# A change to a kernel

A Trainium2 kernel in raw Bass. Each change is traced through the code before it is run; then its result is given, and at the end why.

## The inputs

From the reference program:

~~~python
D_MODEL = 1024
BATCH = 1
SEQ = 256
DEPTH = 1
HEAD_DIM = 128
HEADS_PER_GROUP = 4
DILATED_GROUPS = ((128, 1), (512, 4), (2048, 16))
N_GROUPS = 3
N_ATTN_HEADS = N_GROUPS * HEADS_PER_GROUP
ATTN_QKV_WIDTH = N_ATTN_HEADS * HEAD_DIM
ATTN_OUT_WIDTH = HEADS_PER_GROUP * HEAD_DIM
BAND_BLOCK = 128
LRU_WIDTH = D_MODEL
LRU_HEADS = 4
LRU_HEAD_DIM = LRU_WIDTH // LRU_HEADS
CONV_WIDTH = 4
LRU_C = 8.0
D_FF = 2816
REL_BUCKETS = 32
REL_MAX_DISTANCE = 2048
NORM_EPS = 1e-6
N_BRANCHES = 2
W_IN_COLS = 3 * ATTN_QKV_WIDTH + 2 * LRU_WIDTH + N_BRANCHES * D_MODEL
GRID_W = 64
CTX_LEN = 256
MIX_WIDTH = D_MODEL
RWKV_WIDTH = MIX_WIDTH // 2
HEAD_SIZE = 64
RWKV_HEADS = RWKV_WIDTH // HEAD_SIZE
FNET_WIDTH = MIX_WIDTH - RWKV_WIDTH
FNET_GROUPS = 8
FNET_GROUP_W = FNET_WIDTH // FNET_GROUPS
DECAY_LORA = 64
ICLR_LORA = 64
GATE_LORA = 128
N_DIR = 2
SHIFT_WIDTH = 3 * RWKV_WIDTH + N_DIR * (DECAY_LORA + ICLR_LORA + GATE_LORA)
IN_WIDTH = SHIFT_WIDTH + FNET_WIDTH
TOP_K = 4
def setup_inputs(seed=0):
    out = dict(first_inputs(seed))
    for name, value in second_inputs(seed + 1).items():
        if name != "x":
            out[name + "_2"] = value
    return out
def setup_inputs(seed=0):
    import zlib
    import numpy as np
    out = dict(_drawn_inputs(seed))
    spreads = {}
    factors = {'lru_b_x': 8.0,
     'lru_b_a': 8.0,
     'ffn2_norm_post': 3.153,
     'b_ada_2': 3.713,
     'w2_decay_2': 8.0,
     'a0_2': 3.046,
     'a2_iclr_2': 3.723,
     'r_k_2': 6.254,
     'k_k_2': 3.706,
     'k_a_2': 3.397,
     'gn_g_2': 8.0,
     'gn_b_2': 32.005,
     'b_fno_2': 26.88,
     'b_router_2': 26.603,
     'b1_2': 27.597,
     'b2_2': 8.0,
     'ln2_b_2': 2.806,
     'ln1_b_2': 2.717}
    for name, (base, spread) in spreads.items():
        noise = np.random.default_rng([zlib.crc32(name.encode()), seed]).standard_normal(out[name].shape)
        drawn = base * np.exp(spread * noise) if base else spread * noise
        out[name] = __import__('jax').numpy.asarray(drawn.astype(out[name].dtype))
    for name, factor in factors.items():
        out[name] = (out[name] * factor).astype(out[name].dtype)
    return out
~~~

## The kernel

This version passes the check below. Parts that the changes do not touch are left out, as marked.

~~~python
import math
from contextlib import ExitStack
import concourse.bass as bass
from concourse import mybir
import numpy as np
F32 = mybir.dt.float32
I32 = mybir.dt.int32
U32 = mybir.dt.uint32
ALU = mybir.AluOpType
ACT = mybir.ActivationFunctionType
AX = mybir.AxisListType.X
P = 128
D = 1024
KD = D // P
S = 256
TT = S // P
# ... lines 17 to 20 left out
NHD = NG * HG
DILATION = (1, 4, 16)
BAND = 128
EXT = 384
# ... lines 25 to 30 left out
NE = 32
TOPK = 4
BS = 128
# ... lines 34 to 40 left out
DEEP = 2.0 ** 0.25
LIMIT = 7.0
RMS_EPS, LN_EPS, GN_EPS = 1e-6, 1e-5, 64e-5
# ... lines 44 to 67 left out
BLOCKS = expert_blocks()
NBLK = len(BLOCKS)
CAPACITY = [HALF] * 2 + [BS] * NBIG + [HALF] * (NE - 2 - NBIG)
assert sorted(r for b in BLOCKS for r in b) == list(range(NE))
W1_AT, W2_AT, MTOT = [], [], 0
# ... lines 73 to 79 left out
def shape_constants():
# ... lines 81 to 84 left out
    cols = {}
# ... lines 86 to 89 left out
        before = (r < c) if d == 0 else (r > c)
# ... lines 91 to 95 left out
        before = (ic < jc) if d == 0 else (ic > jc)
        cols[f"pair{d}"] = np.concatenate([before, before | (ic == jc)], 1)
        after = (ic > jc) if d == 0 else (ic < jc)
# ... lines 99 to 104 left out
    ang = 2 * np.pi * np.outer(k, k) / HN
    z = np.zeros((HN, HN))
    blk = lambda m: np.block([[m, z], [z, m]])
    cols["dft_c"] = np.concatenate([blk(np.cos(ang)), blk(np.sin(ang))], 1) / np.sqrt(HN)
    t = np.arange(S)
    ang = 2 * np.pi * ((np.outer(t, t)) % S) / S
    for tt in range(TT):
        cols[f"dft_t{tt}"] = np.cos(ang[tt * P:(tt + 1) * P]) / np.sqrt(S)
        cols[f"dft_s{tt}"] = -np.sin(ang[tt * P:(tt + 1) * P]) / np.sqrt(S)
    cols["earlier"] = r < c
    cols["ones"] = np.ones((P, P))
    cols["slots"] = np.tile(np.arange(3 * BS)[None], (P, 1))
    e = np.arange(NE)
    key = (NE - 1 - e) + (e < 2) * 65536.0
# ... lines 119 to 124 stand in the diff
        names[n] = (at, a.shape[1])
        at += a.shape[1]
    blob = np.concatenate([np.asarray(a, np.float64) for a in cols.values()], 1).astype(f)
    return names, blob
def bias_constants():
    buckets, far = 32, 2048
    dist = 255 - np.arange(EXT)
    half = buckets // 2
    nf = np.maximum(dist, 1).astype(np.float32)
    large = half + (np.log(nf / half) / math.log(far / half) * (buckets - half)).astype(np.int32)
    bucket = np.where(dist < half, dist, np.minimum(large, buckets - 1))
    hot = np.zeros((buckets, NG, EXT), np.float32)
    mask = np.full((1, NG, EXT), NEG, np.float32)
# ... lines 138 to 154 left out
    _n += _rows
NCOLS = _n
assert NCOLS <= 2 * P
SHARED = {
# ... lines 159 to 172 stand in the diff
    "pool_1": (("ctx_shift", 10),),
}
EVENT = {}
for _sem, _events in SHARED.items():
# ... lines 177 to 180 left out
def build(nc, x, out):
    with ExitStack() as ctx:
        table = {}
        counted = {}
        def sems(name):
            name = EVENT.get(name, (name, 0))[0]
            if name not in table:
                table[name] = ctx.enter_context(nc.semaphore(name))
            return table[name]
        def up(name):
            shared, base = EVENT.get(name, (name, 0))
            counted[name] = counted.get(name, 0) + 1
            if shared != name:
                counted[shared] = counted.get(shared, 0) + 1
                assert counted[shared] == base + counted[name], name
            return sems(name), 1
        def at(name, n):
            return sems(name), n + EVENT.get(name, (name, 0))[1]
        def now(name):
            return at(name, counted[name])
# ... lines 201 to 206 left out
        cols = sb("cols", [P, NCOLS])
        stat = sb("stat", [P, 64])
        arena = sb("arena", [P, AW])
        ps = ctx.enter_context(nc.psum_tensor("ps", [P, 8, 512], F32))
        shear = nc.dram_tensor("shear", [NHD, P, EXT], F32, kind="Internal")
        def k_(name, lo=0, n=None, rows=P):
            pos, w = CONST_AT[name]
            return const[0:rows, pos + lo:pos + lo + (w if n is None else n)]
# ... lines 215 to 246 left out
        w2d, a2i, g2g, w0b, a0b, kkb, kab, gngb, gnbb, rkb, modT, cs, cmu, shifted = area(
# ... lines 248 to 261 left out
        rowb, tmpx, h2 = area(arena, [[P, 4, D], [P, TT, D], [P, TT, D]], 0, 8192)
# ... lines 263 to 270 left out
        idx, cnt, ids = idx.bitcast(U32), cnt.bitcast(I32), ids.bitcast(I32)
        glu, sig, lin = area(arena, [[P, D], [P, D], [P, D]], 0, 3072)
        xsT, actT = area(arena, [[P, KD, BS], [P, KD, BS]], 4096, 6144)
        ys, act_ = area(arena, [[P, D], [P, D]], 9216, 11264)
        sel, selg, selT = area(arena, [[P, TT, BS], [P, TT, BS], [P, 3, S]], 11264, 13312)
        rke, gwe, pcol = area(arena, [[P, TT], [P, TT], [P, 1]], 12544, 13312)
        def banks(b, n=1):
            return ps[:, b:b + n, :].rearrange("p a b -> p (a b)")
# ... lines 279 to 318 left out
        def send(e, n):
# ... lines 320 to 326 left out
            for dst, src in loads[n]:
                e.dma_start(dst, src).then_inc(sems(f"w_landed{n % RING}"), 16)
# ... lines 329 to 334 left out
        def norm_stats_act(a, tag, src, after):
            for tt in range(TT):
                a.wait_ge(*at(*after(tt)))
                a.activation(sq[:, :], src(tt), ACT.Square, scale=1.0 / 32, accum_out=stat[:, tt:tt + 1]).then_inc(*up("norm_ss"))
                a.wait_ge(*now("norm_ss"))
            a.wait_ge(*at("norm_ms", nth(NORMS, tag, 1, 1)))
            a.activation(stat[:, 4:6], stat[:, 2:4], ACT.Sqrt).then_inc(*up("norm_root"))
        def norm_stats_dve(d, tag, eps=RMS_EPS):
            d.wait_ge(*at("norm_ss", nth(NORMS, tag, TT, TT)))
            d.tensor_scalar_add(stat[:, 2:4], stat[:, 0:2], eps).then_inc(*up("norm_ms"))
            d.wait_ge(*now("norm_ms"))
            d.wait_ge(*at("norm_root", nth(NORMS, tag, 1, 1)))
            d.reciprocal(stat[:, 6:8], stat[:, 4:6]).then_inc(*up("dve_own"))
# ... lines 348 to 350 left out
        def pre_dve(d, tag, gain):
            norm_stats_dve(d, tag)
            for tt in range(TT):
                d.tensor_scalar(xn[:, tt, :], h[:, tt, :], stat[:, 6 + tt:7 + tt], None, ALU.mult).then_inc(*up("xn"))
                d.wait_ge(*now("xn"))
            for b in range(4):
                tt, k0 = b // 2, 4 * (b % 2)
                d.wait_ge(*at("xn_tp", nth(PRES, tag, 4, b + 1)))
                d.tensor_tensor(uT[:, k0:k0 + 4, tt * P:(tt + 1) * P], ps[:, b, :].rearrange("p (a b) -> p a b", b=P),
                                         col(gain, k0, 4).unsqueeze(2).to_broadcast([P, 4, P]), ALU.mult).then_inc(*up("uT"))
# ... lines 361 to 413 left out
        def post_dve(d, tag, factor):
            norm_stats_dve(d, tag)
            d.wait_ge(*at("post_in", 16 * POSTS.index(tag) + 16))
            for tt in range(TT):
                d.scalar_tensor_tensor(xn[:, tt, :], banks(4 + 2 * tt, 2), stat[:, 6 + tt:7 + tt], post[:, :], ALU.mult, ALU.mult).then_inc(*up("post_free"))
# ... lines 419 to 423 left out
        def proj_pe(pe, tag, n, tiles, i0, freed, kt=KD, src=None, width=S, lo=0):
            landed(pe, n)
            src = uT if src is None else src
# ... lines 427 to 449 left out
        def setup_pe(pe):
# ... lines 451 to 454 left out
            pe.transpose(ps[:, 0, P:P + 48], rows[0:48, 1, :], k_("ident", 0, 48, 48)).then_inc(*up("cols_tp"))
# ... lines 456 to 462 left out
        def setup_dve(d):
            d.wait_ge(*at("cols_tp", 1))
            d.tensor_copy(cols[:, P:NCOLS], ps[:, 0, P:NCOLS]).then_inc(*up("cols"))
            d.tensor_copy(cols[:, 0:ROWS_A], ps[:, 0, 0:ROWS_A]).then_inc(*up("cols"))
            d.wait_ge(*now("cols"))
# ... lines 468 to 473 left out
        def setup_pool(p):
# ... lines 475 to 478 left out
            src = bass.AP(shear, P - 1, [[EXT - 1, P], [P * EXT, NHD], [1, S]])
            p.dma_start(bias[:, :, :], src).then_inc(sems("bias_in"), 16)
# ... lines 481 to 661 left out
        def rec_dve(d):
            z, y, y2, acc, m8 = (stat[:, 24 + 8 * i:32 + 8 * i] for i in range(5))
            d.wait_ge(*at("sp_exp", 1))
            d.tensor_scalar_add(y, z, 2.0).then_inc(*up("dve_own"))
# ... lines 666 to 668 left out
            d.tensor_tensor(y, y, z, ALU.mult).then_inc(*up("dve_own"))
            d.wait_ge(*now("dve_own"))
            d.tensor_tensor(y2, y, y, ALU.mult).then_inc(*up("dve_own"))
# ... lines 672 to 675 left out
                d.tensor_tensor(acc, acc, y2, ALU.mult).then_inc(*up("dve_own"))
                d.wait_ge(*now("dve_own"))
                d.tensor_scalar_add(acc, acc, 1.0 / c).then_inc(*up("dve_own"))
                d.wait_ge(*now("dve_own"))
            d.tensor_tensor(acc, acc, y, ALU.mult).then_inc(*up("dve_own"))
# ... lines 681 to 683 left out
            d.scalar_tensor_tensor(acc, acc, 2.0, m8, ALU.mult, ALU.add).then_inc(*up("dve_own"))
# ... lines 685 to 698 left out
                    d.scalar_tensor_tensor(xc[:, j, :], xr[:, j, i:i + S], cw[i], xc[:, j, :], ALU.mult, ALU.add).then_inc(*up("dve_own"))
# ... lines 700 to 713 left out
            d.tensor_scalar_add(xc[:, :, :], lb[:, :, :], 1.0).then_inc(*up("dve_own"))
# ... lines 715 to 724 left out
            d.tensor_tensor(lt[:, :, :], lt[:, :, :], xc[:, :, :], ALU.mult).then_inc(*up("dve_own"))
            d.wait_ge(*now("dve_own"))
            for j in range(LH):
                d.tensor_tensor_scan(lb[:, j, :], la[:, j, :], lt[:, j, :], 0.0, ALU.mult, ALU.add).then_inc(*up("dve_own"))
# ... lines 729 to 733 left out
                d.tensor_tensor(gates[:, 8 + t[1], :], ps[:, t[1] % 4, 0:S], gates[:, 8 + t[1], :], ALU.mult).then_inc(*up("dve_own"))
# ... lines 735 to 767 left out
        def ln_dve(d, nth_ln, src, dst, gain, shift, s0=32):
            n = len(src)
            mv, rs = stat[:, s0:s0 + 2 * n], stat[:, s0 + 2 * n:s0 + 3 * n]
            part = stat[:, s0 + 3 * n:s0 + 3 * n + 12]
            for i in range(n):
                for half in range(2):
                    d.bn_stats(part[:, 6 * half:6 * half + 6], src[i][:, half * 512:(half + 1) * 512]).then_inc(*up("dve_own"))
                    d.wait_ge(*now("dve_own"))
                d.bn_aggr(mv[:, 2 * i:2 * i + 2], part).then_inc(*up("dve_own"))
                d.wait_ge(*now("dve_own"))
            d.tensor_scalar_add(rs, mv[:, 1:2 * n:2], LN_EPS).then_inc(*up("ln_var"))
            d.wait_ge(*now("ln_var"))
            d.wait_ge(*at("ln_root", nth_ln))
            d.reciprocal(rs, rs).then_inc(*up("dve_own"))
            d.wait_ge(*now("dve_own"))
            for i in range(n):
                d.tensor_scalar(dst[i], src[i], mv[:, 2 * i:2 * i + 1], rs[:, i:i + 1], ALU.subtract, ALU.mult).then_inc(*up("dve_own"))
                d.wait_ge(*now("dve_own"))
                d.tensor_tensor(dst[i], dst[i], gain, ALU.mult).then_inc(*up("dve_own"))
                d.wait_ge(*now("dve_own"))
                d.tensor_tensor(dst[i], dst[i], shift, ALU.add).then_inc(*up("ln_x"))
                d.wait_ge(*now("ln_x"))
        def ln_act(a, nth_ln, n, s0=32):
            rs = stat[:, s0 + 2 * n:s0 + 3 * n]
            a.wait_ge(*at("ln_var", nth_ln))
            a.activation(rs, rs, ACT.Sqrt).then_inc(*up("ln_root"))
# ... lines 794 to 841 left out
        def in2_pe(pe):
            for q in range(8):
# ... lines 844 to 847 left out
                src = ctxt if which == 0 else h
# ... lines 849 to 932 left out
                    d.tensor_tensor(dst, dst, src, ALU.add).then_inc(*up("dve_own"))
# ... lines 934 to 1053 left out
            d.tensor_tensor(kk, tokv(sec, tl, 1), kkb, ALU.mult).then_inc(*up("dve_own"))
            d.wait_ge(*now("dve_own"))
            d.tensor_tensor(y1, kk, kk, ALU.mult).then_inc(*up("dve_own"))
# ... lines 1057 to 1060 left out
            d.tensor_scalar(stat[:, 16:32], stat[:, 16:32], 1e-12, 2.0, ALU.max, ALU.mult).then_inc(*up("dve_own"))
# ... lines 1062 to 1100 left out
        def turn_pe(pe, v, names):
            row = {"A": (2, AXs[v % 2][:, 0, :], "A"), "B": (3, Bt, "R" if lat(v) else "K"), "K": (0, Kt, "P"), "R": (1, Rt, "C")}
            for name in names:
                b, src, read = row[name]
# ... lines 1105 to 1318 left out
        def sums_end_act(a, v):
# ... lines 1320 to 1325 left out
            a.activation(pcs[q], ps[:, 1, 0:2 * HP].rearrange("p (q c) -> p q c", c=2), ACT.Exp, bias=k_("base_all")).then_inc(*up("ex"))
        def turn_act(a, v, names):
            q = v % 2
            col_ = {"A": (2, AR[q][:, 0, :, :]), "B": (3, BT), "K": (0, KT), "R": (1, AR[q][:, 1, :, :])}
            for name in names:
                b, dst = col_[name]
                a.wait_ge(*at("row_tp", nth_row(v, name)))
                a.activation(dst, ps[:, b, :].rearrange("p (q n) -> p q n", n=P), ACT.Copy).then_inc(*up("col"))
        def known_act(a, v):
            a.wait_ge(*at("X_mm", v + 1))
            a.activation(AXs[v % 2][:, 1, :], ps[:, 2, :], ACT.Copy).then_inc(*up("X"))
        def level_act(a, v, l):
            for g in range(2):
                a.wait_ge(*at("Z_mm", 2 * (NL * v + l) + g + 1))
                a.activation(Zs[:, HP * g:HP * (g + 1), :], ps[:, 4 + g, 0:HP * HN].rearrange("p (q n) -> p q n", n=HN), ACT.Copy).then_inc(*up("Z"))
        def solve_act(a, v):
            for g in range(2):
                a.wait_ge(*at("WU_mm", 2 * v + g + 1))
                a.activation(WU[:, HP * g:HP * (g + 1), :], ps[:, g, :].rearrange("p (q n) -> p q n", n=P), ACT.Copy).then_inc(*up("WU"))
        def step_act(a, v, i):
# ... lines 1346 to 1348 left out
            a.activation(state[:, dr, :, :], ps[:, 2 + c, HP * HN:2 * HP * HN].rearrange("p (q n) -> p q n", n=HN), ACT.Copy).then_inc(*up("S"))
# ... lines 1350 to 1352 left out
        def norm_root_act(a, v):
            a.wait_ge(*at("gn_var", v - 3))
            a.activation(stat[:, 48:56], stat[:, 40:48], ACT.Sqrt).then_inc(*up("gn_root"))
# ... lines 1356 to 1403 left out
        def rwkv_pool(p):
            for v in range(NV):
                p.wait_ge(*at("Mb", 2 * v + 2))
                for l in range(NL):
# ... lines 1408 to 1410 left out
                    p.tensor_tensor(ME[:, (n % 2) * RH:(n % 2 + 1) * RH, :], MbT[v % 2][:, 0, :, :],
                                    k_(f"lev{LEVELS[l]}").unsqueeze(1).to_broadcast([P, RH, HN]), ALU.mult).then_inc(*up("ME"))
# ... lines 1413 to 1422 left out
            d.scalar_tensor_tensor(kd[v % 2], av, -1.0, kab, ALU.add, ALU.mult).then_inc(*up("dve_own"))
# ... lines 1424 to 1445 left out
            d.tensor_tensor(bb, bb, rem, ALU.mult).then_inc(*up("dve_own"))
            d.tensor_tensor(rem, kd[v % 2], rem, ALU.mult).then_inc(*up("rem_rows"))
        def masks_dve(d, v):
# ... lines 1449 to 1459 left out
            d.tensor_tensor(TI[q][:, 0, :, :].rearrange("p (b q) n -> p b q n", b=2), halves(2, 0).rearrange("p b (q n) -> p b q n", n=HN),
                            k_(f"first{dr}").unsqueeze(1).unsqueeze(1).to_broadcast([P, 2, HP, HN]), ALU.mult).then_inc(*up("dve_own"))
            d.wait_ge(*now("Mb"))
            d.tensor_tensor(TI[q][:, 1, :, :], MbT[q][:, 0, :, :], k_("lev1").unsqueeze(1).to_broadcast(every), ALU.mult).then_inc(*up("dve_own"))
            d.wait_ge(*now("dve_own"))
            d.tensor_tensor(TI[q], TI[q], id64.unsqueeze(1).unsqueeze(1).to_broadcast([P, 2, RH, HN]), ALU.add).then_inc(*up("T0"))
# ... lines 1466 to 1479 left out
        def decayed_dve(d, v):
            d.tensor_tensor(dec.rearrange("p (c q) n -> p c q n", c=2), id64.unsqueeze(1).unsqueeze(1).to_broadcast([P, 2, HP, HN]),
                            pcs[v % 2].rearrange("p q c -> p c q").unsqueeze(3).to_broadcast([P, 2, HP, HN]), ALU.mult).then_inc(*up("dve_own"))
# ... lines 1483 to 1500 left out
            d.tensor_tensor(o, tokv(sec, tl, 0), kd[v % 2], ALU.mult).then_inc(*up("dve_own"))
# ... lines 1502 to 1507 left out
            d.tensor_reduce(b8, heads(o), AX, ALU.add).then_inc(*up("dve_own"))
            d.wait_ge(*now("dve_own"))
            d.tensor_tensor(heads(o), heads(tokv(sec, tl, 2)), wide8(b8), ALU.mult).then_inc(*up("dve_own"))
        def centre_dve(d, v):
# ... lines 1512 to 1514 left out
            d.tensor_reduce(s4, yv, AX, ALU.add).then_inc(*up("dve_own"))
            d.wait_ge(*now("dve_own"))
            d.tensor_scalar_mul(s8, s8, 1.0 / HN).then_inc(*up("dve_own"))
            d.wait_ge(*now("dve_own"))
            d.tensor_tensor(y0.rearrange("p (q b n) -> p q b n", b=2, n=HN), yv, s4.unsqueeze(3).to_broadcast([P, HP, 2, HN]),
                            ALU.subtract).then_inc(*up("y_in"))
        def spread_dve(d, v):
            d.wait_ge(*at("gn_sq", v - 3))
            d.tensor_reduce(m8, heads(y1), AX, ALU.add).then_inc(*up("dve_own"))
            d.wait_ge(*now("dve_own"))
            d.tensor_scalar(m8, m8, 1.0 / HN, GN_EPS, ALU.mult, ALU.add).then_inc(*up("gn_var"))
        def norm_dve(d, v):
# ... lines 1527 to 1529 left out
            d.reciprocal(r8, r8).then_inc(*up("dve_own"))
# ... lines 1531 to 1550 left out
            d.tensor_scalar_mul(kab, kab, 0.5).then_inc(*up("dve_own"))
# ... lines 1552 to 1613 left out
        def load3_pool(p):
            e = p
            def get(dst, src, name="moe_const"):
                e.dma_start(dst, src).then_inc(sems(name), 16)
# ... lines 1618 to 1630 left out
        def mid_pe(pe):
            mm, tr = pe.matmul, pe.transpose
# ... lines 1633 to 1637 left out
            for i, t0 in enumerate(ROWS):
# ... lines 1639 to 1641 left out
                elif i >= 2:
                    pe.wait_ge(*at("rowb", i - 1))
# ... lines 1644 to 1648 left out
            for b in range(4):
                tt, k0 = b // 2, 4 * (b % 2)
                pe.wait_ge(*at("h2", tt + 1))
                if b == 0:
                    pe.wait_ge(*at("rowb", 4))
# ... lines 1654 to 1677 left out
            pe.wait_ge(*at("perm", 1))
            mm(ps[0:1, 4, 0:NE], k_("expert", 0, 1, NE), perm[0:NE, :], start=True, stop=True)
            mm(ps[0:1, 4, NE:2 * NE], ccol[0:NE, :], perm[0:NE, :], start=True, stop=True).then_inc(*up("ids_mm"))
# ... lines 1681 to 1683 left out
            ins.then_inc(*up("rk_tp"))
            pe.wait_ge(*at("GT", 1))
            pe.wait_ge(*at("rkT", 1))
            for tt in range(TT):
# ... lines 1688 to 1697 stand in the diff
                a.wait_ge(*at("rw_tp", tt + 1))
                act(catT[:, 0:4, tt * P:(tt + 1) * P], ps[:, tt, :].rearrange("p (a b) -> p a b", b=P), ACT.Copy).then_inc(*up("catT"))
            for i in range(4):
                a.wait_ge(*at("row_mm", i + 1))
                act(rowb[:, i, :], banks((2, 0)[i % 2], 2), ACT.Copy).then_inc(*up("rowb"))
            ln_act(a, 2, 2)
            for tt in range(TT):
                a.wait_ge(*at("top", tt + 1))
                act(ek[:, tt, 0:TOPK], top[:, tt, 0:TOPK], ACT.Exp, bias=stat[:, 16 + tt:17 + tt], accum_out=stat[:, 18 + tt:19 + tt]).then_inc(*up("ek"))
                a.wait_ge(*now("ek"))
        def mid_dve(d):
            tt_, stt, ts = d.tensor_tensor, d.scalar_tensor_tensor, d.tensor_scalar
            d.wait_ge(*at("w_used", N_OUT2 + 3))
            d.wait_ge(*at("rowb", 4))
            for tt in range(TT):
                tt_(tmpx[:, tt, :], banks(4 + 2 * tt, 2), rowb[:, 0, :], ALU.mult).then_inc(*up("dve_own"))
                d.wait_ge(*now("dve_own"))
                stt(tmpx[:, tt, :], h[:, tt, :], DEEP, tmpx[:, tt, :], ALU.mult, ALU.add).then_inc(*up("dve_own"))
# ... lines 1716 to 1718 left out
            for tt in range(TT):
                tt_(h2[:, tt, :], h[:, tt, :], rowb[:, 1, :], ALU.mult).then_inc(*up("dve_own"))
                d.wait_ge(*now("dve_own"))
                tt_(h2[:, tt, :], h2[:, tt, :], rowb[:, 2, :], ALU.add).then_inc(*up("h2"))
# ... lines 1723 to 1730 left out
            for tt in range(TT):
                d.wait_ge(*at("logits", tt + 1))
                tt_(lg[:, tt, :], ps[:, 4 + tt, 0:NE], brb, ALU.add).then_inc(*up("dve_own"))
# ... lines 1734 to 1738 left out
                d.tensor_scalar_mul(stat[:, 16 + tt:17 + tt], top[:, tt, 0:1], -1.0).then_inc(*up("top"))
                d.wait_ge(*now("top"))
                d.tensor_copy(idxf[:, tt, :], idx[:, tt, :]).then_inc(*up("dve_own"))
# ... lines 1742 to 1744 left out
                for k in range(1, TOPK):
                    stt(mask[:, tt, :], count32, idxf[:, tt, k:k + 1], mask[:, tt, :], ALU.is_equal, ALU.add).then_inc(*up("mask" if k == TOPK - 1 else "dve_own"))
                    d.wait_ge(*now("mask" if k == TOPK - 1 else "dve_own"))
                d.wait_ge(*at("ek", tt + 1))
                d.reciprocal(stat[:, 20 + tt:21 + tt], stat[:, 18 + tt:19 + tt]).then_inc(*up("dve_own"))
                d.wait_ge(*now("dve_own"))
                ts(ek[:, tt, 0:TOPK], ek[:, tt, 0:TOPK], stat[:, 20 + tt:21 + tt], None, ALU.mult).then_inc(*up("dve_own"))
# ... lines 1752 to 1754 left out
                for k in range(1, TOPK):
                    ts(hot32, count32, idxf[:, tt, k:k + 1], ek[:, tt, k:k + 1], ALU.is_equal, ALU.mult).then_inc(*up("dve_own"))
                    d.wait_ge(*now("dve_own"))
                    tt_(gw[:, tt, :], gw[:, tt, :], hot32, ALU.add).then_inc(*up("gw" if k == TOPK - 1 else "dve_own"))
                    d.wait_ge(*now("gw" if k == TOPK - 1 else "dve_own"))
            d.tensor_copy(mask4.rearrange("p t (r e) -> p t r e", e=NE), mask.unsqueeze(2).to_broadcast([P, TT, 4, NE])).then_inc(*up("mask4"))
            d.wait_ge(*at("rank_mm", 1))
            stt(keys, ps[:, 6, 2 * NE:3 * NE], float(NE), k_("key_row"), ALU.mult, ALU.add).then_inc(*up("dve_own"))
            d.tensor_copy(ccol, ps[:, 6, 3 * NE:3 * NE + 1]).then_inc(*up("dve_own"))
            d.wait_ge(*now("dve_own"))
            stt(rank, ccol, float(NE), k_("key_col"), ALU.mult, ALU.add).then_inc(*up("dve_own"))
# ... lines 1766 to 1768 left out
            d.tensor_reduce(rank, keys, AX, ALU.add).then_inc(*up("dve_own"))
            d.wait_ge(*now("dve_own"))
            ts(perm, count32, rank, None, ALU.is_equal).then_inc(*up("perm"))
            for tt in range(TT):
                stt(rk[:, tt, :], ps[:, 6, tt * NE:(tt + 1) * NE], 1.0, mask[:, tt, :], ALU.add, ALU.mult).then_inc(*up("dve_own"))
# ... lines 1774 to 1776 left out
            tt_(keys[0:1, :], ps[0:1, 4, NE:2 * NE], k_("room", 0, NE, 1), ALU.add).then_inc(*up("dve_own"))
            d.wait_ge(*now("dve_own"))
            d.tensor_reduce(stat[0:1, 61:62], keys[0:1, :], AX, ALU.max).then_inc(*up("dve_own"))
            d.wait_ge(*now("dve_own"))
            d.tensor_copy(ids[0:1, :], ps[0:1, 4, 0:NE])
            d.tensor_copy(cnt[0:1, NE:NE + 1], stat[0:1, 61:62])
            d.tensor_copy(cnt[0:1, 0:NE], keys[0:1, :]).then_inc(*up("cnt"))
            d.wait_ge(*at("gw_tp", 1))
            d.tensor_copy(GT, ps[0:NE, 7, 0:S]).then_inc(*up("GT"))
            d.wait_ge(*at("rk_tp", 1))
            d.tensor_copy(rkT, ps[0:NE, 5, 0:S]).then_inc(*up("rkT"))
            d.wait_ge(*now("ranked"))
            select(d, 0, rk, gw)
            d.wait_ge(*at("sorted_mm", 1))
# ... lines 1791 to 1800 stand in the diff
        def w1_load(e, n, expert, k):
            e.dma_start(chunk(n), x["w1_2"][0, expert, k * P:(k + 1) * P, :].rearrange("a p n -> p (a n)")).then_inc(sems(f"m_landed{n % MC}"), 16)
        def w2_load(e, n, expert, c):
            e.dma_start(chunk(n).rearrange("p (j n) -> p j n", j=2),
                        x["w2_2"][0, expert, 2 * c * P:2 * (c + 1) * P, :].rearrange("a (j p) n -> p (a j) n", p=P)).then_inc(sems(f"m_landed{n % MC}"), 16)
        def moe_sync(e, turns):
            expert = {0: slice(0, 1), 1: slice(1, 2)}
            def room(n):
# ... lines 1809 to 1812 left out
                else:
                    e.wait_ge(*at("m_used", n - MC + 1))
            for s in range(NBLK + 1):
                if s < NBLK:
                    blk = BLOCKS[s]
                    if s == 1:
                        e.wait_ge(*at("cnt", 1))
# ... lines 1820 to 1822 left out
                    for k in range(KD):
                        for a, r in enumerate(blk):
                            n = W1_AT[s] + k * len(blk) + a
                            room(n)
                            w1_load(e, n, expert[r], k)
                if s:
                    blk = BLOCKS[s - 1]
                    for c in range(KD // 2):
                        for a, r in enumerate(blk):
                            n = W2_AT[s - 1] + c * len(blk) + a
                            room(n)
                            w2_load(e, n, expert[r], c)
            def more(i, b, n):
                e.wait_ge(*at("m_used", n + MTOT))
                one = bass.ds(e.value_load(ids[0:1, bass.ds(i, 1)], min_val=0, max_val=NE - 1), 1)
                for k in range(KD):
# ... lines 1839 to 1845 stand in the diff
            pe.wait_ge(*at(f"m_landed{n}", turn * 16 + 16 * (MTOT // MC + 1)))
        def gather_pe(pe):
            for k in range(KD):
                for tt in range(TT):
                    ins = pe.matmul(banks(6, 2)[:, k * BS:(k + 1) * BS], h2[:, tt, k * P:(k + 1) * P], sel[:, tt, :], start=(tt == 0), stop=(tt == 1))
# ... lines 1851 to 1855 left out
        def bias_up_pe(pe, columns):
            w = P // len(columns)
            for q in range(4):
                rows_ = slice(q * NE, (q + 1) * NE)
                for a, c in enumerate(columns):
                    pe.matmul(ps[a * w:(a + 1) * w, q, :], c[rows_, :].to_broadcast([NE, w]), b1q[rows_, :], start=True, stop=False)
# ... lines 1862 to 1869 left out
        def down_pe(pe, w, c, at_):
            for j in range(2):
                for nh in range(2):
                    for a in range(w):
                        n = P // w
                        lo = j * D + nh * 512
                        ins = pe.matmul(ps[a * n:(a + 1) * n, 4 + nh, :], actT[:, 2 * c + j, a * n:(a + 1) * n], chunk(at_ + a)[:, lo:lo + 512],
                                        start=(c == 0 and j == 0), stop=(c == KD // 2 - 1 and j == 1))
                        if j == 1 and nh == 1:
                            yield ins
        def act_tp_pe(pe):
# ... lines 1881 to 1892 stand in the diff
                    with e.Fori(1, 3) as b:
                        with e.If(c > b * BS):
                            n = e.snap(turns)
                            body(i, b, n)
                            e.reg_add(turns, turns, 1)
        def moe_pe(pe, turns):
            def fetch(s):
                pe.wait_ge(*at("sel", s + 1))
                if s >= 3:
                    pe.wait_ge(*at("acc", 2 * (s - 3) + 2))
                select_tp_pe(pe)
                gather_pe(pe)
            def first(s):
                w = len(BLOCKS[s])
# ... lines 1907 to 1915 stand in the diff
                    for ins in up_pe(pe, w, k, W1_AT[s] + k * w):
                        ins.then_inc(*up("m_used"))
            def second(s):
                w = len(BLOCKS[s])
                pe.wait_ge(*at("actT", s + 1))
                if s + 2 < NBLK:
                    pe.wait_ge(*at("selT", s + 3))
                elif s:
                    pe.wait_ge(*at("acc", 2 * (s - 1) + 1))
                for c in range(KD // 2):
                    for a in range(w):
                        moe_landed(pe, W2_AT[s] + c * w + a)
                    for ins in down_pe(pe, w, c, W2_AT[s] + c * w):
                        ins.then_inc(*up("m_used"))
            pe.wait_ge(*at("sorted", 1))
            fetch(0)
            for s in range(NBLK + 1):
                if s < NBLK:
                    first(s)
                if s + 1 < NBLK:
# ... lines 1936 to 1938 left out
                if s < NBLK:
                    pe.wait_ge(*at("act", s + 1))
                    if s + 1 < NBLK:
                        pe.wait_ge(*at("xs", s + 2))
                    elif s > 1:
# ... lines 1944 to 1956 stand in the diff
                select_tp_pe(pe)
                gather_pe(pe)
                pe.wait_ge(*at("xs", n + (NBLK + 1)))
                pe.wait_ge(*at("selT", n + (NBLK + 1)))
                bias_up_pe(pe, [pcol])
# ... lines 1962 to 1966 left out
                pe.wait_ge(*at("act", n + (NBLK + 1)))
                act_tp_pe(pe)
                pe.wait_ge(*at("actT", n + (NBLK + 1)))
                for c in range(KD // 2):
                    more_landed(pe, KD + c, n)
# ... lines 1972 to 1982 stand in the diff
            def fetch(to):
                act(selT[:, to, :], ps[:, 4, 0:S], ACT.Copy).then_inc(sems("selT"), 1)
            a.wait_ge(*at("sel_tp", 1))
            fetch(0)
            a.wait_ge(*at("gathered", 1))
            act(xsT[:, :, :], xs_bank, ACT.Copy).then_inc(sems("xs"), 1)
            for s in range(NBLK + 1):
                if s + 1 < NBLK:
                    a.wait_ge(*at("sel_tp", s + 2))
                    fetch((s + 1) % 3)
                if s < NBLK:
                    a.wait_ge(*at("glu", s + 1))
                    act(sig, glu, ACT.Sigmoid, scale=1.702).then_inc(sems("sig"), 1)
# ... lines 1996 to 2004 stand in the diff
                a.wait_ge(*at("gathered", n + (NBLK + 1)))
# ... lines 2006 to 2014 stand in the diff
            first = k_("slots", 0, n)
            for tt in range(TT):
                for a, r in enumerate(BLOCKS[s]):
                    d.tensor_scalar(sel[:, tt, a * n:(a + 1) * n], first, ranks[:, tt, r:r + 1], None, ALU.is_equal)
# ... lines 2019 to 2021 left out
        def moe_dve(d, turns):
            ts, stt, tt_ = d.tensor_scalar, d.scalar_tensor_tensor, d.tensor_tensor
            hidden_in = banks(0, 4)
            def hidden(n):
                ts(glu, hidden_in[:, 0:2 * D:2], LIMIT, None, ALU.min).then_inc(sems("glu"), 1)
                ts(lin, hidden_in[:, 1:2 * D:2], LIMIT, -LIMIT, ALU.min, ALU.max).then_inc(sems("lin"), 1)
                d.wait_ge(*at("lin", n))
                d.wait_ge(*at("glu", n))
                stt(lin, lin, 1.0, glu, ALU.add, ALU.mult).then_inc(sems("prod"), 1)
# ... lines 2031 to 2060 stand in the diff
                d.tensor_copy(gwe, gws[:, :, bass.ds(i, 1)].rearrange("p a b -> p (a b)")).then_inc(sems("cols_e"), 1)
                d.wait_ge(*at("cols_e", n + 1))
                at_ = const[:, bass.ds(b * BS + CONST_AT["slots"][0], BS)]
                for tt in range(TT):
                    ts(sel[:, tt, :], at_, rke[:, tt:tt + 1], None, ALU.is_equal)
                    ins = ts(selg[:, tt, :], at_, rke[:, tt:tt + 1], gwe[:, tt:tt + 1], ALU.is_equal, ALU.mult)
# ... lines 2067 to 2083 stand in the diff
                at_ = COL_AT[name]
                src = x[name]
                if len(src.shape) == 3:
                    src = src.rearrange("a b c -> (a b c)")
                elif len(src.shape) == 2:
                    src = src.rearrange("a b -> (a b)")
                e.dma_start(rows[at_ % P:at_ % P + n, at_ // P, :], src.rearrange("(r c) -> r c", c=P)).then_inc(sems(name_in), 16)
        @block.sync
        def _(e):
# ... lines 2093 to 2095 left out
            turns = e.alloc_register("further_blocks_sp")
            e.reg_mov(turns, 0)
            moe_sync(e, turns)
            for tt in range(TT):
                e.wait_ge(*at("ln_x", 7 + tt))
                e.dma_start(out[0, tt * P:(tt + 1) * P, :], acc[:, tt, :]).then_inc(sems("out_done"), 16)
            e.wait_ge(*at("out_done", 16 * TT))
        @block.scalar
        def _(a):
# ... lines 2105 to 2111 left out
            a.wait_ge(*at("cols", 2))
            softplus_act(a)
            qkv_out(a, lambda o, i: a.activation(o, i, ACT.Copy), 0)
# ... lines 2115 to 2120 left out
            ln_act(a, 1, 4)
            in2_shift_act(a)
            rwkv_act(a)
            mid_act(a)
            turns = a.alloc_register("further_blocks_a")
# ... lines 2126 to 2132 stand in the diff
            d.wait_ge(*at("x_in", 16))
            ffn_dve(d, "f1", "ffn1_norm_pre", lambda j: bias_dve(d, j - 4))
            post_dve(d, "p1", 0.5)
            pre_dve(d, "mix", "mix_norm_pre")
# ... lines 2137 to 2146 left out
            turns = d.alloc_register("further_blocks_d")
            d.reg_mov(turns, 0)
            d.wait_ge(*at("cnt", 1))
# ... lines 2150 to 2167 left out
        def _(pe):
# ... lines 2169 to 2178 left out
            turns = pe.alloc_register("further_blocks_pe")
            pe.reg_mov(turns, 0)
            pe.wait_ge(*at("cnt", 1))
# ... lines 2182 to 2194 left out
    arrays.update(const=CONST_BLOB, hot=BIAS_HOT, mask=BIAS_MASK)
# ... lines 2196 to 2201 left out
~~~

## The check

Each version is built for the chip and then run in the instruction-level simulator with its race detector on. The run must end, and the outputs must be finite and agree with the reference within bounds. A version can fail by a data race, a semaphore race, a deadlock, NaN or inf, wrong values, a read of memory that it has not written, or a refusal by the build. The simulator fills memory that was never written with NaN and refuses most reads of bytes that still belong to an earlier tile.

## Change 1, to the kernel above

~~~diff
--- before.py
+++ after.py
@@ -119,6 +119,7 @@
     cols["key_row"] = np.tile(key[None], (P, 1))
     cols["key_col"] = np.tile(key, 4)[:, None]
     cols["expert"] = np.tile(e, 4)[:, None]
+    cols["own"] = (np.arange(P) % NE)[:, None] == np.arange(2)[None]
     cols["room"] = np.tile(BS - np.array(CAPACITY)[None], (P, 1))
     names, at = {}, 0
     for n, a in cols.items():
@@ -159,14 +160,14 @@
     "pe_1": (("cols_tp", 1), ("ext_mm", 12), ("qk", 16), ("v", 4), ("att_scores", 8), ("rec", 21), ("lru", 14),
              ("attb", 6), ("recb", 5), ("hT2_tp", 8), ("in2", 12), ("xcs_mm", 8), ("spec_mm", 4), ("fno_mm", 4),
              ("rw_tp", 2), ("row_mm", 4), ("h2_tp", 4), ("logits", 2), ("rank_mm", 1), ("gw_tp", 1), ("ids_mm", 1),
-             ("rk_tp", 1), ("sorted_mm", 1), ("acc_mm", 2)),
+             ("rk_tp", 1), ("sorted_mm", 1)),
     "act_1": (("sp_exp", 1), ("qk_out0", 12), ("v_out0", 4), ("att_exp", 8), ("gate_out", 24), ("lru_gate", 16),
               ("lru_tanh", 8), ("lru_sqrt", 1), ("cs", 2), ("p_read", 20), ("lora", 2), ("xcs", 8), ("spec", 4),
               ("fno", 4), ("catT", 2), ("rowb", 4), ("ek", 2)),
     "dve_1": (("cols", 2), ("ext", 12), ("qk_out1", 12), ("v_out1", 4), ("att_scored", 8), ("decay8", 1),
               ("xr_out", 8), ("lru_gx", 8), ("lru_ratio", 1), ("att_merged", 8), ("recT", 1), ("rec_merged", 8),
               ("cmu", 3), ("modT", 2), ("hT2", 16), ("lat_shift", 16), ("mask4", 1), ("perm", 1), ("ranked", 1), ("cnt", 1), ("GT", 1),
-              ("rkT", 1), ("sorted", 1), ("acc0", 2)),
+              ("rkT", 1), ("sorted", 1), ("b2g", 1)),
     "dve_2": (("att_max", 8), ("xc", 8), ("log_a", 8), ("gw", 2)),
     "dve_3": (("att_prob", 8), ("h2", 2), ("h2T", 4), ("top", 2)),
     "dve_4": (("attnT", 4), ("mask", 2)),
@@ -1688,10 +1689,6 @@
                 mm(ps[:, 6, tt * NE:(tt + 1) * NE], rkT[:, tt * P:(tt + 1) * P], perm[0:NE, :], start=True, stop=True)
                 ins = mm(ps[:, 6, (2 + tt) * NE:(3 + tt) * NE], GT[:, tt * P:(tt + 1) * P], perm[0:NE, :], start=True, stop=True)
             ins.then_inc(*up("sorted_mm"))
-            for tt in range(TT):
-                for nh in range(2):
-                    ins = mm(ps[:, 2 * tt + nh, :], GT[:, tt * P:(tt + 1) * P], b2s[:, nh * 512:(nh + 1) * 512], start=True, stop=True)
-                ins.then_inc(*up("acc_mm"))
         def mid_act(a):
             act = a.activation
             for tt in range(TT):
@@ -1791,10 +1788,7 @@
             d.tensor_copy(rks[:, :, :], ps[:, 6, 0:2 * NE].rearrange("p (a b) -> p a b", b=NE)).then_inc(*up("dve_own"))
             d.tensor_copy(gws[:, :, :], ps[:, 6, 2 * NE:4 * NE].rearrange("p (a b) -> p a b", b=NE)).then_inc(*up("sorted"))
             d.wait_ge(*now("sorted"))
-            for tt in range(TT):
-                d.wait_ge(*at("acc_mm", tt + 1))
-                d.tensor_copy(acc[:, tt, :], banks(2 * tt, 2)).then_inc(*up("acc0"))
-            d.wait_ge(*now("acc0"))
+            tt_(b2s, b2s, rowb[0:NE, 3, :], ALU.mult).then_inc(*up("b2g"))
         def chunk(n):
             return ringf[:, (n % MC) * CHUNK:(n % MC + 1) * CHUNK]
         FIRST = (N_OUT2 % RING) * SLOT // CHUNK
@@ -1839,7 +1833,7 @@
                     w1_load(e, k, one, k)
                 for c in range(KD // 2):
                     w2_load(e, KD + c, one, c)
-            moe_more(e, turns, more)
+            moe_more(e, turns, most_tokens(e), more)
         def moe_landed(pe, n):
             pe.wait_ge(*at(f"m_landed{n % MC}", 16 * (n // MC + 1)))
         def more_landed(pe, n, turn):
@@ -1881,12 +1875,18 @@
             for j in range(KD):
                 ins = pe.transpose(banks(6, 2)[:, j * P:(j + 1) * P], act_[:, j * P:(j + 1) * P], ident)
             ins.then_inc(sems("act_tp"), 1)
-        def scatter_pe(pe, tt, src):
+        def scatter_pe(pe, tt, src, biases, written):
+            tokens = slice(tt * P, (tt + 1) * P)
             for nh in range(2):
-                ins = pe.matmul(ps[:, 4 + 2 * tt + nh, :], src[:, tt * P:(tt + 1) * P], ys[:, nh * 512:(nh + 1) * 512], start=True, stop=True)
-            ins.then_inc(sems("scat"), 1)
-        def moe_more(e, turns, body):
-            most = e.value_load(cnt[0:1, NE:NE + 1], min_val=0, max_val=2 * S)
+                cut = slice(nh * 512, (nh + 1) * 512)
+                written(nh)
+                ins = pe.matmul(ps[:, 4 + 2 * tt + nh, :], src[:, tokens], ys[:, cut], start=True, stop=not biases)
+                if biases:
+                    ins = pe.matmul(ps[:, 4 + 2 * tt + nh, :], GT[:, tokens], b2s[:, cut], start=False, stop=True)
+                ins.then_inc(sems("scat"), 1)
+        def most_tokens(e):
+            return e.value_load(cnt[0:1, NE:NE + 1], min_val=0, max_val=2 * S)
+        def moe_more(e, turns, most, body):
             with e.If(most > BS):
                 with e.Fori(0, NE) as i:
                     c = e.value_load(cnt[0:1, bass.ds(i, 1)], min_val=0, max_val=2 * S)
@@ -1907,9 +1907,7 @@
                 pe.wait_ge(*at("xs", s + 1))
                 if s:
                     pe.wait_ge(*at("lin", s))
-                else:
-                    pe.wait_ge(*at("acc0", 2))
-                bias_up_pe(pe, [perm[:, r:r + 1] for r in BLOCKS[s]])
+                bias_up_pe(pe, [perm[:, r:r + 1] if s else k_("own", r, 1) for r in BLOCKS[s]])
                 for k in range(KD):
                     for a in range(w):
                         moe_landed(pe, W1_AT[s] + k * w + a)
@@ -1944,13 +1942,15 @@
                         pe.wait_ge(*at("acc", 2 * (s - 2) + 2))
                     act_tp_pe(pe)
                 if s:
-                    pe.wait_ge(*at("ys", s))
-                    scatter_pe(pe, 0, selT[:, (s - 1) % 3, :])
+                    if s == 1:
+                        pe.wait_ge(*at("b2g", 1))
+                    scatter_pe(pe, 0, selT[:, (s - 1) % 3, :], s == 1, lambda nh: pe.wait_ge(*at("ys", 2 * (s - 1) + nh + 1)))
                     if s < NBLK:
                         pe.wait_ge(*at("actT", s + 1))
                     else:
                         pe.wait_ge(*at("acc", 2 * (s - 2) + 2))
-                    scatter_pe(pe, 1, selT[:, (s - 1) % 3, :])
+                    scatter_pe(pe, 1, selT[:, (s - 1) % 3, :], s == 1, lambda nh: None)
+            most = most_tokens(pe)
             pe.wait_ge(*at("acc", 2 * NBLK))
             def more(i, b, n):
                 pe.wait_ge(*at("sel", n + (NBLK + 1)))
@@ -1972,11 +1972,11 @@
                     for ins in down_pe(pe, 1, c, KD + c):
                         if c == KD // 2 - 1:
                             ins.then_inc(sems("m_used"), 1)
-                pe.wait_ge(*at("ys", n + (NBLK + 1)))
+                pe.wait_ge(*at("ys", n * 2 + (2 * NBLK + 2)))
                 for tt in range(TT):
-                    scatter_pe(pe, tt, selT[:, 0, :])
+                    scatter_pe(pe, tt, selT[:, 0, :], False, lambda nh: None)
                 pe.wait_ge(*at("acc", n * 2 + (2 * NBLK + 2)))
-            moe_more(pe, turns, more)
+            moe_more(pe, turns, most, more)
         def moe_act(a, turns):
             act = a.activation
             xs_bank = banks(6, 2).rearrange("p (k n) -> p k n", k=KD)
@@ -1996,9 +1996,10 @@
                 if s + 1 < NBLK:
                     a.wait_ge(*at("gathered", s + 2))
                     act(xsT[:, :, :], xs_bank, ACT.Copy).then_inc(sems("xs"), 1)
-                if s:
-                    a.wait_ge(*at("m_used", W2_AT[s - 1] + KD // 2 * len(BLOCKS[s - 1])))
-                    act(ys, banks(4, 2), ACT.Copy).then_inc(sems("ys"), 1)
+                if s < NBLK:
+                    a.wait_ge(*at("act_tp", s + 1))
+                    act(actT[:, :, :], xs_bank, ACT.Copy).then_inc(sems("actT"), 1)
+            most = most_tokens(a)
             def more(i, b, n):
                 a.wait_ge(*at("sel_tp", n + (NBLK + 1)))
                 fetch(0)
@@ -2006,9 +2007,9 @@
                 act(xsT[:, :, :], xs_bank, ACT.Copy).then_inc(sems("xs"), 1)
                 a.wait_ge(*at("glu", n + (NBLK + 1)))
                 act(sig, glu, ACT.Sigmoid, scale=1.702).then_inc(sems("sig"), 1)
-                a.wait_ge(*at("m_used", n + (MTOT + 1)))
-                act(ys, banks(4, 2), ACT.Copy).then_inc(sems("ys"), 1)
-            moe_more(a, turns, more)
+                a.wait_ge(*at("act_tp", n + (NBLK + 1)))
+                act(actT[:, :, :], xs_bank, ACT.Copy).then_inc(sems("actT"), 1)
+            moe_more(a, turns, most, more)
         def select(d, s, ranks, gates_):
             w = len(BLOCKS[s])
             n = P // w
@@ -2031,30 +2032,56 @@
                 d.wait_ge(*at("prod", n))
                 d.wait_ge(*at("sig", n))
                 tt_(act_, lin, sig, ALU.mult).then_inc(sems("act"), 1)
-            def turned(n):
-                d.wait_ge(*at("act_tp", n))
-                d.tensor_copy(actT[:, :, :], banks(6, 2).rearrange("p (k n) -> p k n", k=KD)).then_inc(sems("actT"), 1)
-            def add(tt, n):
-                d.wait_ge(*at("scat", n))
+            def gated():
+                for nh in range(2):
+                    cut = slice(nh * 512, (nh + 1) * 512)
+                    tt_(ys[:, cut], ps[:, 4 + nh, :], rowb[:, 3, cut], ALU.mult).then_inc(sems("ys"), 1)
+            def add(tt):
                 tt_(acc[:, tt, :], acc[:, tt, :], banks(4 + 2 * tt, 2), ALU.add).then_inc(sems("acc"), 1)
+            mv, rs, part = stat[:, 32:36], stat[:, 36:38], stat[:, 38:62]
+            def spread_of(tt, nh):
+                return d.bn_stats(part[:, 12 * tt + 6 * nh:12 * tt + 6 * nh + 6], acc[:, tt, nh * 512:(nh + 1) * 512])
+            def moments(tt):
+                return d.bn_aggr(mv[:, 2 * tt:2 * tt + 2], part[:, 12 * tt:12 * tt + 12])
             d.wait_ge(*at("gathered", 1))
             select(d, 1, rks, gws)
             for s in range(NBLK + 1):
                 if s < NBLK:
                     d.wait_ge(*at("m_used", W1_AT[s] + KD * len(BLOCKS[s])))
                     hidden(s + 1)
-                    turned(s + 1)
                 if s:
+                    if s == NBLK:
+                        most = most_tokens(d)
+                        tt_(rks[:, :, :], rks[:, :, :], k_("room").unsqueeze(1).to_broadcast([P, TT, NE]), ALU.add).then_inc(sems("shifted"), 1)
+                        d.wait_ge(*at("shifted", 1))
+                    d.wait_ge(*at("m_used", W2_AT[s - 1] + KD // 2 * len(BLOCKS[s - 1])))
+                    gated()
                     for tt in range(TT):
                         if s > 1:
                             d.wait_ge(*at("acc", 2 * (s - 2) + tt + 1))
-                        add(tt, 2 * (s - 1) + tt + 1)
+                        if s == NBLK:
+                            for nh in range(2):
+                                d.wait_ge(*at("scat", 4 * (s - 1) + 2 * tt + nh + 1))
+                                cut = slice(nh * 512, (nh + 1) * 512)
+                                half, full = up("acc_half"), (sems("acc"), 1)
+                                tt_(acc[:, tt, cut], acc[:, tt, cut], ps[:, 4 + 2 * tt + nh, :], ALU.add).then_inc(*(full if nh else half))
+                                if nh:
+                                    d.wait_ge(*at("acc", 2 * (s - 1) + tt + 1))
+                                else:
+                                    d.wait_ge(*now("acc_half"))
+                                spread_of(tt, nh).then_inc(*up("dve_own"))
+                            d.wait_ge(*now("dve_own"))
+                            moments(tt).then_inc(*up("dve_own"))
+                        else:
+                            d.wait_ge(*at("scat", 4 * (s - 1) + 2 * tt + 2))
+                            if s > 1:
+                                add(tt)
+                            else:
+                                stt(acc[:, tt, :], h[:, tt, :], DEEP, banks(4 + 2 * tt, 2), ALU.mult, ALU.add).then_inc(sems("acc"), 1)
                 if s + 2 < NBLK:
                     d.wait_ge(*at("gathered", s + 2))
                     select(d, s + 2, rks, gws)
-            d.wait_ge(*at("acc", 2 * NBLK))
-            tt_(rks[:, :, :], rks[:, :, :], k_("room").unsqueeze(1).to_broadcast([P, TT, NE]), ALU.add).then_inc(sems("shifted"), 1)
-            d.wait_ge(*at("shifted", 1))
+            d.wait_ge(*now("dve_own"))
             def more(i, b, n):
                 d.tensor_copy(rke, rks[:, :, bass.ds(i, 1)].rearrange("p a b -> p (a b)"))
                 d.tensor_copy(pcol, perm[:, bass.ds(i, 1)])
@@ -2067,17 +2094,30 @@
                 ins.then_inc(sems("sel"), 1)
                 d.wait_ge(*at("more_up", n + 1))
                 hidden(n + (NBLK + 1))
-                turned(n + (NBLK + 1))
+                d.wait_ge(*at("m_used", n + (MTOT + 1)))
+                gated()
                 for tt in range(TT):
-                    add(tt, n * 2 + (2 * NBLK + tt + 1))
+                    d.wait_ge(*at("scat", n * 4 + (4 * NBLK + 2 * tt + 2)))
+                    add(tt)
                 d.wait_ge(*at("acc", n * 2 + (2 * NBLK + TT)))
-            moe_more(d, turns, more)
+                for tt in range(TT):
+                    for nh in range(2):
+                        ins = spread_of(tt, nh)
+                ins.then_inc(sems("more_spread"), 1)
+                d.wait_ge(*at("more_spread", n + 1))
+                for tt in range(TT):
+                    ins = moments(tt)
+                ins.then_inc(sems("more_moments"), 1)
+                d.wait_ge(*at("more_moments", n + 1))
+            moe_more(d, turns, most, more)
+            d.tensor_scalar_add(rs, mv[:, 1:4:2], LN_EPS).then_inc(*up("ln_var"))
             for tt in range(TT):
-                tt_(acc[:, tt, :], acc[:, tt, :], rowb[:, 3, :], ALU.mult).then_inc(*up("dve_own"))
+                stt(acc[:, tt, :], acc[:, tt, :], mv[:, 2 * tt:2 * tt + 1], ln2g, ALU.subtract, ALU.mult).then_inc(*up("dve_own"))
+                if tt == 0:
+                    d.wait_ge(*at("ln_root", 3))
+                    d.reciprocal(rs, rs).then_inc(*up("dve_own"))
                 d.wait_ge(*now("dve_own"))
-                stt(acc[:, tt, :], h[:, tt, :], DEEP, acc[:, tt, :], ALU.mult, ALU.add).then_inc(*up("dve_own"))
-                d.wait_ge(*now("dve_own"))
-            ln_dve(d, 3, [acc[:, 0, :], acc[:, 1, :]], [acc[:, 0, :], acc[:, 1, :]], ln2g, ln2b)
+                stt(acc[:, tt, :], acc[:, tt, :], rs[:, tt:tt + 1], ln2b, ALU.mult, ALU.add).then_inc(*up("ln_x"))
         block = ctx.enter_context(nc.Block())
         def load_rows(e, which, name_in):
             for name, n in which:
@@ -2126,7 +2166,8 @@
             a.reg_mov(turns, 0)
             a.wait_ge(*at("cnt", 1))
             moe_act(a, turns)
-            ln_act(a, 3, 2)
+            a.wait_ge(*at("ln_var", 3))
+            a.activation(stat[:, 36:38], stat[:, 36:38], ACT.Sqrt).then_inc(*up("ln_root"))
         @block.vector
         def _(d):
             setup_dve(d)
~~~

### Trace

1. The hunks, in order.
- Constants: a new `own` block, [128, 2], one where `p % NE` equals the column. `room` moves two columns along.
- `SHARED`: `acc_mm` leaves `pe_1`. In `dve_1`, `acc0` (2) becomes `b2g` (1).
- `mid_pe`: the four GT × b2s matmuls into banks 0-3 go.
- `mid_dve`: the copy into `acc` goes, and `b2s` is scaled in place by `rowb[0:NE, 3, :]`.
- `moe_sync`: `moe_more` takes `most_tokens(e)`.
- `scatter_pe`: waits through `written(nh)`, an optional bias matmul, and one `scat` per half.
- `first(0)`: no `acc0` wait, and `own` replaces `perm`.
- PE loop: `ys` waits 2 per block, `b2g` wait at s == 1.
- `moe_act`: copies `actT` from banks 6-7 instead of `ys` from 4-5.
- `moe_dve`: `gated()` writes `ys`, the first add seeds from `h`, and the last block adds by halves with `acc_half`, `bn_stats` and `bn_aggr`. `more` gets `more_spread` and `more_moments`. The tail layer norm is written out.
- ACT tail: an explicit `ln_var` wait and Sqrt on `stat[:, 36:38]`.

2. `own`. Does block 0 only use ranks 0 and 1? `moe_sync` indexes `expert[r]` from `{0: slice(0, 1), 1: slice(1, 2)}` before it waits on `cnt`, so yes. The key adds 65536 for e < 2. Counts times 32 reach at most 8192, so rank 0 is expert 0 and rank 1 is expert 1. `own[p, r]` equals `perm` repeated over four row groups. Closed.

3. `SHARED` order. `up` asserts `counted[shared] == base + counted[name]`. In `mid_dve` the order is rkT, sorted, b2g, which is the order in the tuple. In `pe_1`, `sorted_mm` is now last, as in the code. No printed line still names `acc0` or `acc_mm`. Closed.

4. `b2s` and GT. The DVE reads rowb row 3 after `d.wait_ge(*at("rowb", 4))`. That row is arena 3072-4096, and `glu, sig, lin` end at 3072, so it survives. The wait for the DMA that loads `b2s`, and the placement of GT and `b2s`, are in omitted lines, so whether they survive until s == 1 cannot be told. The PE read is ordered by `pe.wait_ge(*at("b2g", 1))`.

5. Scatter. For s = 1: `written(0)` waits ys ≥ 1, then bank 4 is written while the DVE may still read bank 5 in `gated`; these are different banks. `written(1)` waits ys ≥ 2 before bank 5. The group is `start=True, stop=False` then `start=False, stop=True` in one bank with nothing between, so the Trainium skill's PSUM page makes it one clean accumulation. The second scatter writes banks 6-7 after `actT` ≥ 2, which ACT raises once it has read them. Closed.

6. `ys` reuse. Does `gated` for block s-1 overwrite `ys` while scatter s-2 reads it? The previous DVE trip waited `scat` ≥ 4(s-2)+2 and 4(s-2)+4, so all four matmul pairs are done. The counts match, since each block raises `scat` 4 times. In `more`, the wait `n * 4 + 4 * NBLK + 2 * tt + 2` also agrees, as does `ys` ≥ 2n+2·NBLK+2.

7. `actT` on ACT. In trip s it waits `act_tp` ≥ s+1. The PE raises that after `act` ≥ s+1 and, where s+1 < NBLK, `xs` ≥ s+2. ACT gives `sig` and `xs` earlier in the same trip, so there is no cycle. The overwrite of `actT` follows the earlier down matmuls if `second(s-1)` stands in the omitted lines before the transposes. The chunk order (W1 of s, then W2 of s-1) fits that.

8. Banks 0-3 at `first(0)`. The removed wait guarded the copy into `acc`, which is gone. Their older readers, `h2T` included, precede the DVE's `sorted`, awaited by `pe.wait_ge(*at("sorted", 1))`. Closed.

9. `acc` seeding. At s = 1, `stt(acc, h, DEEP, banks...)` is its first write, with no earlier read. At s = 2 the wait is `acc` ≥ tt+1. One PSUM input only, so it is legal.

10. The last block, s == NBLK. The lines run inside `for tt` and `for nh`:
`half, full = up("acc_half"), (sems("acc"), 1)`
`... .then_inc(*(full if nh else half))`
`else: d.wait_ge(*now("acc_half"))`.
`up` is a counting function: `counted[name] = counted.get(name, 0) + 1`. Is it called when nh = 1 although its result is thrown away? Yes; the tuple is built before the choice. By hand:
- tt 0, nh 0: counted 1; the instruction raises `acc_half` to 1; wait ≥ 1 passes.
- tt 0, nh 1: counted 2; the instruction raises `acc`; `acc_half` stays 1.
- tt 1, nh 0: counted 3; the instruction raises `acc_half` to 2; `now` gives 3, so the wait is ≥ 3.

11. Can anything else raise `acc_half`? It stands in no `SHARED` tuple: the hunk covers the table down to `dve_4`, and `acc_half` is in none of the printed entries. So `EVENT.get` gives it base 0 and its own semaphore. The only increment is in this expression, on the vector engine. The next would come after the stuck wait, and there is none even there: tt = 1, nh = 1 raises `acc`. The value stays at 2 and the wait for 3 never ends.

12. Who hangs with it? `acc` stops at 2·NBLK − 1. The PE waits `acc` ≥ 2·NBLK after its loop. ACT waits `ln_var` ≥ 3 and SP waits `ln_x` ≥ 7. This does not depend on data or schedule.

13. Remaining places. `part` is `stat[:, 38:62]`, 24 columns, apart from `mv` (32-36) and `rs` (36-38). `stat[0:1, 61:62]` was read into `cnt` long before. In the tail, `mv` is awaited by `now("dve_own")`, and the reciprocal and first `stt` are covered by one wait before `rs` is used. `ln_x` still reaches 7 and 8. Three semaphore names are new (`acc_half`, `more_spread`, `more_moments`); the total in use cannot be formed.

14. Weighing. The survival of GT and `b2s`, and the wait for the load of `b2s`, are open because their lines are missing, and no printed line shows a fault there. The `acc_half` wait is certain: the vector engine waits for 3 where only 2 increments exist. The forecast is a hang at the second token tile of the last expert block.

Verdict before the run: it deadlocks (chance of passing: 3 in 100).

### Result

The version failed with a data race.

~~~text
PsumBankConflict: PSUM bank conflict (core 0): PE WRITE(ps) and the earlier Activation READ(ps) both use PSUM bank 6, partitions 0-31, and nothing orders them: the earlier instruction is Activation instruction #456 and engine PE is only synchronized with Activation instructions through #455.
Prior Instruction I-3945 : ACT Activation wait:S[act_tp]>=1 out=[dt.float32@arena_set+5120:[[21900, 128], [1, 1024]]] in=[dt.float32@ps_set+3072:[[4096, 128], [1, 1024]], 0, 1, 0] func=ActivationFunctionType.Copy  update:S[actT]++1
Current Instruction I-13779 :  PE Matmult out=[dt.float32@ps_set+3072:[[4096, 128], [1, 128]]] in=[dt.float32@arena_set+11264:[[21900, 128], [1, 128]], dt.float32@arena_set+6144:[[21900, 128], [1, 128]]] start_tensor_calc=True stop_tensor_calc=False tile_size=(128, 128) tile_position=(0, 0) 
~~~

## Trying a fix

The message sets a PE `Matmult` (I-13779) against `Activation` #456 (I-3945), with PE synchronized only through #455. The write, at 3072 of `ps`, with moving operand at 11264 (`sel`), is `gather_pe`; the read waits `act_tp` >= 1 and is block 0's `actT` copy. #455 fits the preceding `xs` copy, awaited by `first(1)`. The likely caller is `fetch(2)`, before `second(0)`. Formerly the vector engine copied `actT`, then raised `sel` to 3; moving that copy to ACT broke this order. The PE waits `actT` >= s + 1 only under `if s:`, so trip 0 is uncovered. `fetch` needs the count, beside the `sel` wait on which the old order rested. Steps 10 and 11 found a second fault, the `acc_half` wait for 3 against 2 increments; it needs `up` only for nh = 0.

~~~diff
--- before.py
+++ after.py
@@ -1899,4 +1899,6 @@
             def fetch(s):
                 pe.wait_ge(*at("sel", s + 1))
+                if s >= 2:
+                    pe.wait_ge(*at("actT", s - 1))
                 if s >= 3:
                     pe.wait_ge(*at("acc", 2 * (s - 3) + 2))
@@ -2064,6 +2066,5 @@
                                 d.wait_ge(*at("scat", 4 * (s - 1) + 2 * tt + nh + 1))
                                 cut = slice(nh * 512, (nh + 1) * 512)
-                                half, full = up("acc_half"), (sems("acc"), 1)
-                                tt_(acc[:, tt, cut], acc[:, tt, cut], ps[:, 4 + 2 * tt + nh, :], ALU.add).then_inc(*(full if nh else half))
+                                tt_(acc[:, tt, cut], acc[:, tt, cut], ps[:, 4 + 2 * tt + nh, :], ALU.add).then_inc(*((sems("acc"), 1) if nh else up("acc_half")))
                                 if nh:
                                     d.wait_ge(*at("acc", 2 * (s - 1) + tt + 1))
~~~

Before `fetch(2)` gathers, `actT` >= 1 now puts block 0's read of banks 6-7 first; later trips already waited for theirs. ACT reaches that copy after `xs` 2 and `act_tp` 1, neither of which needs `fetch(2)`, so no cycle appears. `acc_half` is counted once per tile: waits 1 and 2 meet increments 1 and 2. The survival of `GT` and `b2s` until s == 1, which rests on omitted lines, is the main remaining risk. Chance of passing: 83 in 100.

The patched version passed the check.

The pass bears out that the added `actT` wait removes the race, and that with `up` called only for nh = 0 no hang is left. The patch cures both, though neither hunk was tested alone and nothing ran on a chip. In `fetch(2)` the wait also holds back `select_tp_pe`, whose result ACT reads from bank 4. The cause says the PE waits `actT` ≥ s + 1 "only under `if s:`"; `second` has `pe.wait_ge(*at("actT", s + 1))` without that test, but `second(0)` comes after `fetch(2)`. The calls stand in left-out lines; their order follows from the `selT` wait named below.

## Why change 1 failed

Two engines that touch one PSUM bank and quadrant have to be ordered, whichever of them reads; the Trainium skill's PSUM page gives this rule. Before the change the vector engine's own program order protected the read, because `turned(1)` stood ahead of `select(d, 2, ...)`.

A chip could return wrong data to the reader or raise a collision. The matmuls of `first(1)` stand between and may hide it (not run).

The second fault has its own rule: a wait taken from `now` may count only increments that instructions really raise, so no call of `up` whose result is thrown away may stand before such a wait on the same name.

The trace in hindsight. Step 7 followed `act(actT[:, :, :], xs_bank, ACT.Copy)` as a writer of `actT` and as a possible cycle. It never asked who next writes banks 6-7 after ACT's read. Step 5 asked that for the scatter alone, and no step visited `fetch(2)`. The order could be read from a printed wait: `second(0)` waits `at("selT", s + 3)`, which needs the transposes of `fetch(2)`, so its `actT` wait comes too late to protect that fetch.

Step 2 draws a false conclusion. The 65536 sets experts 0 and 1 apart from the rest, but their own two keys differ by 1 while a count is multiplied by 32, so the counts decide between them and `perm` may swap them. `own` is still right, because `expert` and `select(d, 0, rk, gw)` also name experts 0 and 1 outright.

Steps 10 to 12 hold by the code. That hang was not run by itself, because the race in trip 1 is met first; the patched version calls `up("acc_half")` only for nh = 0 and runs to its end. Step 14 and the verdict foresaw a failure, but forecast the hang of the last block where the race came first.

To carry over. When a PSUM read moves from one engine to another, list the later accesses to that bank by other engines and check that each is ordered after the new reader, above all in the first trips, where waits under `if s` are absent.
